# A change to a kernel

A Trainium2 kernel in raw Bass. Each change is traced through the code before it is run; then its result is given, and at the end why.

## The inputs

From the reference program:

~~~python
D_MODEL = 2048
BATCH = 1
SEQ = 256
DEPTH = 1
MEM_LEN = 256
MIX_W = D_MODEL
LRU_W = MIX_W // 4
LRU_BLOCKS = 4
LRU_CONV = 4
LRU_C = 8.0
ML_W = 3 * MIX_W // 8
ML_HEADS = 4
ML_DH = ML_W // ML_HEADS
ML_QKV_BLOCK = 4
ML_CONV = 4
ML_CHUNK = 128
MO_W = MIX_W - LRU_W - ML_W
MO_HEADS = 6
MO_DH = MO_W // MO_HEADS
MOBA_BLOCK = 256
MOBA_TOPK = 3
MOBA_Q_CHUNK = 16
XA_HEADS = 4
XA_DH = 128
XA_W = XA_HEADS * XA_DH
RMS_EPS = 1e-6
LN_EPS = 1e-5
NEG_INF = -1e30
SPLIT_SIZES = (LRU_W, LRU_W, ML_W, ML_W, ML_W, ML_HEADS, ML_HEADS, MO_W, MO_W, MO_W, MO_W)
IN_COLS = sum(SPLIT_SIZES)
SPLIT_POINTS = tuple(int(v) for v in np.cumsum(SPLIT_SIZES)[:-1])
DEPTH_2 = 2
GRID_W = 64
CTX_LEN = 256
N_MIXERS = 2
N_POOL_LAYERS = (DEPTH_2 + N_MIXERS - 1) // N_MIXERS
N_MLA_LAYERS = DEPTH_2 // N_MIXERS
POOL_WIDTH = D_MODEL
POOL_GROUPS = 4
POOL_GROUP_DIM = POOL_WIDTH // POOL_GROUPS
POOL_WINDOWS = (2, 4, 8, 16)
MLA_HEADS = 16
Q_LORA_RANK = 512
KV_LORA_RANK = 512
Q_BLOCK = 128
def setup_inputs(seed=0):
    out = dict(first_inputs(seed))
    for name, value in second_inputs(seed + 1).items():
        if name != "x":
            out[name + "_2"] = value
    return out
def setup_inputs(seed=0):
    import zlib
    import numpy as np
    out = dict(_drawn_inputs(seed))
    spreads = {}
    factors = {'mix_norm_g': 2.87,
     'lru_ba': 8.0,
     'lru_bx': 8.0,
     'ml_conv_b': 5.031,
     'ml_bi': 64.0,
     'ml_norm_g': 7.864,
     'xa_norm_g': 8.0,
     'mem_norm_g': 8.0,
     'ada_b_2': 3.274,
     'pool_b_grp_2': 8.0,
     'mla_q_norm_2': 3.429}
    for name, (base, spread) in spreads.items():
        noise = np.random.default_rng([zlib.crc32(name.encode()), seed]).standard_normal(out[name].shape)
        drawn = base * np.exp(spread * noise) if base else spread * noise
        out[name] = jnp.asarray(drawn.astype(out[name].dtype))
    for name, factor in factors.items():
        out[name] = (out[name] * factor).astype(out[name].dtype)
    return out
~~~

## The kernel

This version passes the check below. Parts that the changes do not touch are left out, as marked.

~~~python
from contextlib import ExitStack
import numpy as np
import concourse.bass as bass
from concourse import mybir
F32 = mybir.dt.float32
F32R = mybir.dt.float32r
ACT = mybir.ActivationFunctionType
ALU = mybir.AluOpType
AX = mybir.AxisListType
P = 128
T = 256
D = 2048
KD = D // P
GW = 512
KC = 4
# ... lines 16 to 18 left out
class Product:
    def __init__(self, name, w, chunks, groups, tiles, seqs, kind, k_groups=1, stride=GW, width=None, pack=None,
                 half=0, src="xs", dest=None, col0=0, korder=None, banks=8, first=None):
        self.name, self.w = name, w
        self.chunks = chunks
# ... lines 24 to 34 left out
        self.korder = korder or list(range(chunks))
# ... lines 36 to 40 left out
def plan(steps):
# ... lines 42 to 45 left out
    for p in steps:
        p.chunk0, p.tile0 = chunk, tile
# ... lines 48 to 50 left out
        chunk += p.chunks * p.groups
        tile += (p.tiles - 1) * p.groups
        p.bank, p.bank_wait = {}, {}
# ... lines 54 to 113 left out
class Steps:
# ... lines 115 to 117 left out
    def inc(self, ins, *key):
        self.done += 1
        assert self.order[key] == self.done, (key, self.order[key], self.done)
        ins.then_inc(self.sem, 1)
        if self.chain:
            self.chain.wait_ge(self.sem, self.done)
    def wait(self, eng, *key):
        eng.wait_ge(self.sem, self.order[key])
def build(nc, a, out):
# ... lines 127 to 154 left out
    mo = Product("mo", mw_out, 4, 4, 2, 1, "token", width=GW, banks=4)
    pool_chain = [pu[3], pu[2], pg[3], pu[1], pg[2], pu[0], pg[1], pgate[3], pg[0], pgate[2], pgate[1], pgate[0], po]
    products = [kv, win_a, win_b, win_c, mixa, mixo, xq, xo] + pool_chain + [cq, mg01, mg2, ckv, kr, mg3]
    for j in range(8):
# ... lines 159 to 164 stand in the diff
    ada.update({p: 1 for p in ukv[2:7]})
    SPARSE = {win_c: {divmod(c, 4): 2 for c in range(1, 24, 2)},
# ... lines 167 to 173 left out
    for p in products:
        for key in [(p.name, i, j) for i in range(p.groups) for j in range(p.chunks)]:
# ... lines 176 to 182 left out
    with ctx:
# ... lines 184 to 192 left out
        BIG = sb("big", [P, NB, T])
        BIGR = nc.alloc_sbuf_tensor_at("big_rounded", [P, NB, T], F32R, offset=nc.sbuf_base - NB * T * 4)
        XS_AT = nc.sbuf_base
        XS = sb("operand", [P, KD, 2, 2 * T], F32R)
        PS_AT = nc.sbuf_base
        PS = sb("operand_small", [P, KC, 2, 2 * T], F32R)
        XSF = nc.alloc_sbuf_tensor_at("scratch", [P, KD, 2, 2 * T], F32, offset=XS_AT)
        PSF = nc.alloc_sbuf_tensor_at("scratch_small", [P, KC, 2, 2 * T], F32, offset=PS_AT)
        RAW = sb("raw", [P, 2, KC, GW])
        HI = sb("w_high", [P, 2, KC, GW], F32R)
        LO = sb("w_low", [P, 2, KC, GW], F32R)
# ... lines 204 to 220 left out
        PB = [ctx.enter_context(nc.psum_tensor(f"bank{i}", [P, 512], F32)) for i in range(8)]
        raw_ready = [[sem(f"raw_ready{n}{h}") for h in range(2)] for n in range(2)]
        hi_ready, lo_ready, chunk_done, tile_done = sem("hi_ready"), sem("lo_ready"), sem("chunk_done"), sem("tile_done")
# ... lines 224 to 240 left out
            return XSF[:, n // 2, n % 2, T:2 * T]
        SMALL = PSF[:, :, :, :].rearrange("p k a t -> p (k a t)")
# ... lines 243 to 249 stand in the diff
                if c >= 2:
                    sp.wait_ge(lo_ready, 2 * (c - 2) + h + 1)
                row = (p.korder[j] * KC + 2 * h) * P
                src = p.w[row:row + 2 * P, cols].rearrange("(k p) n -> p k n", p=P)
                sp.dma_start(RAW[:, slot, 2 * h:2 * h + 2, 0:p.width], src).then_inc(raw_ready[slot][h], 16)
# ... lines 255 to 263 left out
        def sp_unit(sp, u):
            part, us = u % 8, u % 2
            if u >= 2 and in_strips(u - 2):
                sp.wait_ge(strips_done, (u - 2 - STRIP0) // 2 + 1)
            elif u >= 2:
                sp.wait_ge(ada_link, links(u - 1))
            layer, m = divmod(u // 8, 12)
            src = a["ada_w_2"][layer, 2 * part * P:2 * (part + 1) * P, GW * m:GW * (m + 1)]
            sp.dma_start(ARAW[:, us], src.rearrange("(k p) n -> p k n", p=P)).then_inc(unit_in(u)[0], 16)
# ... lines 273 to 284 left out
                return [lambda buf, raw, r=r: buf[:, :, 0:64] if raw else buf[:, :, 64 * r:64 * r + 64] for r in range(2)]
            return [lambda buf, raw: buf[:, :, 0:p.width]]
# ... lines 287 to 293 stand in the diff
                if c >= 2:
                    act.wait_ge(chunk_done, 2 * (c - 2) + h + 1)
                ks = slice(2 * h, 2 * h + 2)
                for view in packed(p):
# ... lines 298 to 304 stand in the diff
                ks = slice(2 * h, 2 * h + 2)
                for view in packed(p):
                    ins = nc.vector.tensor_sub(view(LO[:, slot, ks, :], False), view(RAW[:, slot, ks, :], True),
                                               view(HI[:, slot, ks, :], False).bitcast(F32))
                ins.then_inc(lo_ready, 1)
        def wait_tile(eng, p, i, n):
# ... lines 311 to 317 stand in the diff
                    return tile(p.dest[p.tiles * i + n])
                return BIG[:, p.dest[n]:p.dest[n] + 2, :].rearrange("p a t -> p (a t)")
# ... lines 320 to 334 left out
        def act_evac(act, p, i, only=None):
            for n in range(p.tiles) if only is None else [only]:
                if p.kind == "copy1":
                    wait_tile(act, p, i, n)
                    nc.scalar.activation(dest_ap(p, i, n), PB[p.bank[i, n]][:, 0:T], ACT.Copy).then_inc(act_freed, 1)
                elif p.kind == "copy2":
# ... lines 341 to 348 left out
                    nc.scalar.activation(d, src, ACT.Copy).then_inc(act_freed, 1)
                elif p.kind == "heads1" and n < 2:
                    wait_tile(act, p, i, n)
                    nc.scalar.activation(BIGR[:, p.dest[n], :], PB[p.bank[i, n]][:, 0:T], ACT.Copy).then_inc(heads_high, 1)
                elif p.kind == "keys2":
                    wait_tile(act, p, i, n)
                    if n % 2:
                        v0, v1 = p.dest[1] + n // 2, p.dest[3] + n // 2
                        nc.scalar.activation(BIG[:, v0:v1 + 1:v1 - v0, :].rearrange("p h (t d) -> p h t d", d=P),
                                             PB[p.bank[i, n]][:, :].rearrange("p (t h d) -> p h t d", t=2, h=2),
                                             ACT.Copy).then_inc(act_freed, 1)
                    else:
                        nc.scalar.activation(rounded(p.dest[n]), PB[p.bank[i, n]][:, :], ACT.Copy).then_inc(heads_high, 1)
# ... lines 362 to 368 left out
                elif p.kind == "gain2":
# ... lines 370 to 373 left out
                    for q in range(2):
                        nc.scalar.activation(d[:, q * T:(q + 1) * T], bank[:, q * T:(q + 1) * T], ACT.Copy,
# ... lines 376 to 389 left out
        def dve_evac(dve, p, i, only=None):
            for n in range(p.tiles) if only is None else [only]:
# ... lines 392 to 396 left out
                if p.kind == "heads1":
                    j, bank = uq.index(p), PB[p.bank[i, n]][:, 0:T]
# ... lines 399 to 404 left out
                if p.kind == "keys2":
                    j, h = ukv.index(p), n // 2
# ... lines 407 to 429 left out
        def dve_unit(dve, u):
            part, us = u % 8, u % 2
# ... lines 432 to 434 left out
            elif part == 0 and u >= 8:
# ... lines 436 to 438 left out
            for k in range(2):
                for v in range(sides):
                    if (part == 0 or u == STRIP1) and k == 0:
                        ins = nc.vector.tensor_scalar(own(v), ARAW[:, us, k], SC[:, v, 2 * part:2 * part + 1], None, ALU.mult)
                    else:
                        dve.wait_ge(ada_link, links(u) + sides * k + v + 1 - sides)
                        ins = nc.vector.scalar_tensor_tensor(own(v), ARAW[:, us, k],
                                                             SC[:, v, 2 * part + k:2 * part + k + 1], own(v),
# ... lines 447 to 464 left out
        def pe_strips(pe, u):
# ... lines 466 to 469 left out
            for q in range(4):
# ... lines 471 to 474 left out
                ins = pe.matmul(PB[4][32 * q:32 * q + 32, :], ZC[:, 2 * (w % 8) + k, 11 - m:43 - m], ARAW[:, w % 2, k, :],
                                start=False, stop=False, skip_group_check=True)
            ins.then_inc(strips_done, 1)
        def pe_ada(pe, b):
# ... lines 479 to 486 left out
            else:
                for g in range(4):
                    h, v = divmod(g, 2)
                    r, half = 12 * v + m, slice(T * h, T * h + T)
                    if b in (0, 12):
                        other = slice(T * (1 - h), T * (1 - h) + T)
                        pe.matmul(PB[4][32 * g:32 * g + 32, other], PICK[:, 32:64], ACC[:, v, other], start=True, stop=False,
                                  skip_group_check=True)
                    ins = pe.matmul(PB[4][32 * g:32 * g + 32, half], PICK[:, 31 - r:63 - r], ACC[:, v, half], start=b in (0, 12),
                                    stop=b in (11, 19), skip_group_check=True)
# ... lines 497 to 501 left out
        def act_rows(act, turn):
# ... lines 503 to 505 left out
            nc.scalar.activation(ROWS[turn], PB[4][:, :], ACT.Copy).then_inc(rows_moved, 1)
# ... lines 507 to 510 left out
        gate_dve = steps("gate_rows_dve", [(x, q) for q in range(4) for x in ("b", "g")])
        def pool_gate_rows(pool):
            pool.wait_ge(chunk_done, 2 * (mg3.chunk0 + mg3.chunks))
# ... lines 514 to 518 left out
        def dve_last_gates(dve, q):
# ... lines 520 to 522 left out
            gate_dve.inc(nc.vector.tensor_tensor(GATE[q], halves(PB[3][:, :]), GATE_BIAS[q], ALU.add), "b", q)
            gate_dve.inc(nc.vector.tensor_tensor(GATE[q], GATE[q], GATE_GAIN[q], ALU.mult), "g", q)
        def pe_rows(pe, turn):
            pe.wait_ge(rows_moved, turn + 1)
            for n in range(4):
                ins = pe.matmul(PB[TURN_BANK[turn]][:, 24 * n:24 * n + 24], ROWS[turn][:, n * P:(n + 1) * P], SUM4[:, :],
                                start=True, stop=True, skip_group_check=True)
# ... lines 530 to 533 left out
        def pe_block(pe, p, i, j, n, k):
            slot = (p.chunk0 + p.chunks * i + j) % 2
            bank = PB[p.bank[i, n]]
            kk = p.korder[j] * KC + k
            hi, lo = HI[:, slot, k, n * P:(n + 1) * P], LO[:, slot, k, n * P:(n + 1) * P]
            first, last = j == 0 and k == 0, j == p.chunks - 1 and k == KC - 1
# ... lines 540 to 554 left out
        def pe_bank(pe, p, i, n):
            if p.bank_wait[i, n]:
                pe.wait_ge(freed[p.bank_wait[i, n][0]], p.bank_wait[i, n][1])
        def pe_chunk(pe, p, i, j, slab=None):
            c = p.chunk0 + p.chunks * i + j
            for h in range(2):
                pe.wait_ge(lo_ready, 2 * c + h + 1)
                for n in range(p.tiles):
# ... lines 563 to 566 left out
                    if n == p.tiles - 1:
                        ins.then_inc(chunk_done, 1)
                    elif h == 1 and j == p.chunks - 1:
                        ins.then_inc(tile_done, 1)
# ... lines 571 to 577 left out
        def pe_half(pe, p, j, seq, tiles, last):
            c = p.chunk0 + j
            for h in range(2):
                pe.wait_ge(lo_ready, 2 * c + h + 1)
                for n in tiles:
                    if seq and h == 0 and j == 0:
                        pe_bank(pe, p, 0, n)
                    for k in (2 * h, 2 * h + 1):
                        slot, kk = c % 2, p.korder[j] * KC + k
# ... lines 587 to 591 left out
                if last and n == p.tiles - 1:
                    ins.then_inc(chunk_done, 1)
        def pe_tile(pe, p, n):
            if n == 0:
                pe.wait_ge(lo_ready, 2 * p.chunk0 + 1)
            pe_bank(pe, p, 0, n)
            for k in range(KC):
                if n == 0 and k == 2:
                    pe.wait_ge(lo_ready, 2 * p.chunk0 + 2)
                ins = pe_block(pe, p, 0, 0, n, k)
            if n == p.tiles - 1:
                ins.then_inc(chunk_done, 2)
            else:
                ins.then_inc(tile_done, 1)
        def pe_value_tile(pe, p, m):
            slot, n = p.chunk0 % 2, 2 * m + 1
# ... lines 608 to 615 left out
            if m:
                ins.then_inc(chunk_done, 2)
            else:
                ins.then_inc(tile_done, 1)
# ... lines 620 to 685 left out
        def load_rows(eng, rows, src, h, loaded):
            eng.dma_start(rows[:, h], src[h * P:(h + 1) * P, :]).then_inc(loaded[h], 16)
# ... lines 688 to 699 left out
        def act_norm_high(act, n, first=0, last=None):
            for k in range(first, n["nk"] if last is None else last):
                act.wait_ge(hf_ready, n["hf0"] + k + 1)
                if n["shift"] is None:
                    nc.scalar.activation(n["dst"](k, 0), hf_tile(n, k), ACT.Copy).then_inc(xh_ready, 1)
# ... lines 705 to 909 left out
        def sp_front(sp):
            def load(t0, src, q, loaded):
                sp.dma_start(four_of(t0, q), src[:, 4 * q:4 * q + 4, :]).then_inc(loaded[q], 16)
# ... lines 913 to 927 left out
        def stage_end(eng, me):
            stages[me] += 1
            eng.drain().then_inc(ends[me], 1)
            for other in ends:
                if other != me:
                    eng.wait_ge(ends[other], stages[me])
# ... lines 934 to 985 left out
        def dve_lru_scale(dve):
# ... lines 987 to 991 left out
            lru_dve.inc(v.scalar_tensor_tensor(sp4, spz, 2.0, spt, ALU.mult, ALU.add), "sp")
            lru_dve.wait(dve, "sp")
# ... lines 994 to 1046 left out
        def act_split(act, name, k, src, dst):
            nc.scalar.activation(dst, src, ACT.Copy).then_inc(split_hi, 1)
# ... lines 1049 to 1189 left out
        def pe_project(pe, i):
# ... lines 1191 to 1198 left out
            st.inc(pe.matmul(PB[6][:, T:T + P], UCT(i)[:, 0:P], BD(3 * i + 1), start=True, stop=True,
                             skip_group_check=True), "k", i)
# ... lines 1201 to 1227 left out
        def pe_states(pe, h):
# ... lines 1229 to 1232 left out
            for n, (t, r0, r1, off) in enumerate(segs(h)):
                w = WK(h)[:, off:off + r1 - r0]
                pe.matmul(bank[r0:r1, 256 * n:256 * n + DH], w, VTV[:, 0, DH * h:DH * (h + 1)], start=True, stop=True,
                          skip_group_check=True)
                ins = pe.matmul(bank[r0:r1, 256 * n + DH:256 * n + 193], w, ones[:, 0:1], start=True, stop=True,
                                skip_group_check=True)
# ... lines 1239 to 1272 left out
        def dve_keys(dve, h):
            mp_act.wait(dve, "kt", 5)
# ... lines 1275 to 1783 left out
                    act_split(act, "mo", h, tile(MZ[h]), mo_operand(h, 0))
# ... lines 1785 to 1787 left out
                    act_split(act, "mo", h, tile(MZ[h]), mo_operand(h, 0))
# ... lines 1789 to 1823 left out
                    dve_split(dve, "mo", h, tile(MZ[h]), mo_operand(h, 1), mo_operand(h, 0))
                output(5)
                for h in (4, 5):
                    dve_split(dve, "mo", h, tile(MZ[h]), mo_operand(h, 1), mo_operand(h, 0))
# ... lines 1828 to 1870 left out
        def pe_mixo(pe):
# ... lines 1872 to 1874 left out
            for c in range(8):
                i, j = divmod(c, 2)
                if c < 2:
                    pe.wait_ge(split_lo, splits["mo"] + (2, 6)[c])
# ... lines 1879 to 1893 left out
        def act_mixo(act):
# ... lines 1895 to 1903 left out
            act.wait_ge(split_lo, splits["mo"] + 6)
# ... lines 1905 to 1921 left out
            for j in range(4):
# ... lines 1923 to 1925 left out
                if j == 1:
                    act.wait_ge(chunk_done, 2 * (mixo.chunk0 + 8))
# ... lines 1928 to 2099 left out
        def act_pooled(act, g, n):
            pool_dve.wait(act, "p", g, n)
            if g < 3:
                act.wait_ge(chunk_done, 2 * (pg[g + 1].chunk0 + 1))
# ... lines 2104 to 2110 left out
        def act_gated(act, q):
            last = pg[0] if q == 3 else pgate[0]
            act.wait_ge(chunk_done, 2 * (last.chunk0 + last.chunks))
# ... lines 2114 to 2235 left out
        def pe_pools(pe):
            for p in pool_chain:
                ready = None
                if p in pg:
                    ready = lambda e, j, g=pg.index(p): e.wait_ge(split_lo, splits[f"pp{g}"] + 4)
# ... lines 2241 to 2282 left out
        def pe_po_half(pe, j, h, seqs):
            c = po.chunk0 + 4 * 3 + j
            pe.wait_ge(lo_ready, 2 * c + h + 1)
            for n in range(4):
                for k in (2 * h, 2 * h + 1):
                    slot, kk = c % 2, po.korder[j] * KC + k
# ... lines 2289 to 2302 left out
                if (j, h) == (3, 1) and seqs == (1,) and n < 3:
                    ins.then_inc(tile_done, 1)
            if seqs != (0,):
                ins.then_inc(chunk_done, 1)
# ... lines 2307 to 2328 left out
        def act_shift_columns(act, k0, k1):
            out_, shift = shift_of(k0, k1, 0)
            act.wait_ge(md, MODS1)
            act.wait_ge(chunk_done, 2 * (po.chunk0 + (14 if k0 >= 8 else 16)))
            nc.scalar.activation(out_, shift, ACT.Copy).then_inc(shift_high, 1)
        def dve_shift_columns(dve, k0, k1):
            out_, shift = shift_of(k0, k1, 1)
            dve.wait_ge(shift_high, 1 if k0 >= 8 else 2)
            nc.vector.tensor_sub(out_, shift, XS[:, k0:k1, 0, T:T + 2].bitcast(F32)).then_inc(shift_low, 1)
        def act_raw_operand(act, g):
            post_dve.wait(act, "x", g)
            for k in range(4 * (3 - g), 4 * (3 - g) + 4):
                nc.scalar.activation(XS[:, k, 0, 0:T], tile(k), ACT.Copy, scale=MODS[:, 0, k:k + 1]).then_inc(raw_high, 1)
# ... lines 2342 to 2362 left out
        def act_latents(act):
# ... lines 2364 to 2385 left out
            for j in range(4):
                act.wait_ge(chunk_done, 2 * (cq.chunk0 + j + 1))
# ... lines 2388 to 2532 left out
        def pe_latents(pe):
            xs = lambda n, k: pe.wait_ge(xs_ready, norms[n]["xs0"] + k)
            def sums(bank, src, c0=0):
                for k in range(4):
                    ins = pe.matmul(PB[bank][:, c0:c0 + T], ones[:, :], BIG[:, src + k, :], start=k == 0, stop=k == 3,
                                    skip_group_check=True)
                return ins
            def square_sums(q):
                post_act.wait(pe, "x", q)
                for k in range(4):
                    ins = pe.matmul(PB[5][:, 0:T], ones[:, :], SQX[q % 2][:, k, :], start=q == 0 and k == 0,
                                    stop=q == 3 and k == 3, skip_group_check=True)
# ... lines 2545 to 2547 left out
            post_pe.inc(pe.matmul(PB[5][:, 0:T], ones[:, :], ACC2[:, 0:T], start=True, stop=True, skip_group_check=True), "ry")
# ... lines 2549 to 2560 left out
            for i in range(2):
                for j in range(4):
# ... lines 2563 to 2565 left out
                    if (i, j) == (0, 2):
                        po_dve.wait(pe, "sc", 3)
                        post_act.wait(pe, "rx")
                        post_pe.inc(pe.matmul(PB[5][:, T:2 * T], ones[:, :], ACC2[:, T:2 * T], start=True, stop=True,
                                              skip_group_check=True), "ryc")
# ... lines 2571 to 2582 left out
            pe.matmul(PB[5][:, 0:T], ones[:, :], tile(64), start=True, stop=True, skip_group_check=True)
            post_pe.inc(pe.matmul(PB[5][:, T:2 * T], ones[:, :], tile(68), start=True, stop=True, skip_group_check=True), "kv")
            post_pe.inc(pe.matmul(PB[4][:, 0:T], ones[:, :], tile(16), start=True, stop=True, skip_group_check=True), "cq")
# ... lines 2586 to 2597 left out
        q_low = lambda j, h: XS[:, 12 + 2 * (j % 2), h, 0:T]
        k_low = lambda h: XS[:, 15, :, 0:T] if h == 0 else BIGR[:, 47:65:17, :]
        q_rope = lambda j, h: XS[:, 13, h, 0:T] if j < 7 else BIGR[:, 44 + h, :]
        rope_in = sem("rope_in")
        OT = BIG[:, 65:67, :]
        PP = [BIG[:, 20 + 2 * h:22 + 2 * h, :].rearrange("p a t -> p (a t)") for h in range(2)]
        PPT = [BIG[:, 24 + 2 * h:26 + 2 * h, :].rearrange("p a t -> p (a t)") for h in range(2)]
        mla_scale = float(192) ** -0.5
        def order(first, *parts):
            names = list(first)
            for j in range(10):
                for back, part in parts:
                    if 0 <= j - back <= 7:
                        names += [(n[0], j - back) + n[1:] for n in part]
            return names
        la_pe = steps("latent_pe", order([("kr",)], (2, [("o", 3)]),
                      (1, [("s", 0), ("s", 1), ("t", 0), ("o", 0), ("s", 2), ("t", 1), ("o", 1), ("s", 3)]),
                      (1, [("t", 2)]), (0, [("rot",)]), (1, [("o", 2), ("t", 3)])))
        la_act = steps("latent_act", order([], (2, [("hi",)]), (1, [("e", 0), ("e", 1),
                       ("pt", 0), ("e", 2), ("pt", 1), ("e", 3), ("pt", 2), ("pt", 3)])))
        la_dve = steps("latent_dve", order([("kr1",), ("kr2",), ("kr3",), ("kh",), ("kl",)], (2, [("o", 3)]),
# ... lines 2619 to 2622 left out
        def dve_rope(dve, x, turned_x, names, key):
            v, st = nc.vector, la_dve
# ... lines 2625 to 2627 left out
            st.inc(v.tensor_tensor(x, x, RTMP, ALU.add), names[2], *key)
        q_of = lambda j: Q_SETS[j % 2]
# ... lines 2630 to 2635 stand in the diff
                bank = PB[5 + u % 2]
                if u >= 2:
                    la_act.wait(pe, "e", a, u - 2)
                elif u == 0:
# ... lines 2640 to 2645 stand in the diff
                pe.matmul(halves(bank[:, :]), q_hi, k_low(h), start=False, stop=False)
                pe.matmul(bank[:, :], q_lo, k_hi, start=False, stop=False)
                pe.matmul(bank[:, :], q_rope(a, h)[:, rows_], KRH, start=False, stop=False)
                la_pe.inc(pe.matmul(bank[:, :], q_rope(a, h)[:, rows_], KRL, start=False, stop=True), "s", a, u)
            def turn_rope(j):
# ... lines 2651 to 2653 left out
                else:
                    la_dve.wait(pe, "kr1")
                la_pe.inc(pe.matmul(PB[5][:, 0:T], ROT, tile(q_of(j)[2]), start=True, stop=True), "rot", j)
            def probs(a, u):
                la_dve.wait(pe, "nr", a, u)
# ... lines 2659 to 2662 left out
                for kt in range(4):
                    ins = pe.transpose(PB[7][:, kt * P:(kt + 1) * P], PP[u % 2][:, kt * P:(kt + 1) * P], ident[:, :])
                la_pe.inc(ins, "t", a, u)
# ... lines 2666 to 2676 stand in the diff
                products_on, a = j < 8, j - 1
                att = 0 <= a < 8
                def beside_last(c):
                    if j == 8:
                        pe_tokens(pe, 0, c)
                def product(p, n):
                    if products_on:
                        if p is ukv and n == 3 and j and j % 2 == 0:
                            gate_dve.wait(pe, "b", j // 2 - 1)
                        if p is ukv and n % 2:
                            pe_value_tile(pe, p[j], n // 2)
# ... lines 2688 to 2693 stand in the diff
                    pe.wait_ge(dve_freed, ukv[a].free0 + 2)
                    if a % 2:
# ... lines 2696 to 2716 left out
                    scores(a, 3)
                    probs(a, 2)
# ... lines 2719 to 2724 stand in the diff
        def act_pairs(act):
            s = nc.scalar.activation
            def exponentials(a, u):
                m = AST[:, 2 * (u % 2):2 * (u % 2) + 2]
                la_dve.wait(act, "nm", a, u)
                b, w = before(a, u, 2)
# ... lines 2731 to 2734 left out
            def transposed(a, u):
                la_pe.wait(act, "t", a, u)
                b, w = before(a, u, 2)
                if b >= 0:
                    la_pe.wait(act, "o", b, w)
                la_act.inc(s(PPT[u % 2], PB[7][:, :], ACT.Copy), "pt", a, u)
            act_high(act, ukv[0], 0, 0)
# ... lines 2742 to 2752 stand in the diff
                if att:
                    exponentials(a, 0)
                if j < 8:
                    act_high(act, uq[j + 1] if j < 7 else mo, 0, 0)
                if j == 8:
                    act_high(act, mo, 0, 2)
# ... lines 2759 to 2767 left out
                    exponentials(a, 2)
                    transposed(a, 1)
# ... lines 2770 to 2776 stand in the diff
                if j < 8:
                    act_evac(act, ukv[j], 0, 3)
# ... lines 2779 to 2782 left out
                if j == 7:
                    act_high(act, mo, 0, 1)
        def dve_pairs(dve):
            v, st = nc.vector, la_dve
# ... lines 2787 to 2794 left out
                st.inc(v.reciprocal(m[:, 1:2], m[:, 1:2]), "rs", a, u)
                st.inc(v.tensor_scalar(PP[u % 2], PP[u % 2], m[:, 1:2], None, ALU.mult), "nr", a, u)
# ... lines 2797 to 2803 stand in the diff
                if n < len(mine):
                    dve_unit(dve, mine[n])
# ... lines 2806 to 2817 left out
            def low_out(b):
                la_act.wait(dve, "hi", b)
                st.inc(v.tensor_sub(XS[:, 2 * b:2 * b + 2, 1, 0:T], OT, XS[:, 2 * b:2 * b + 2, 0, 0:T].bitcast(F32)), "lo", b)
            def rope_keys():
# ... lines 2822 to 2824 left out
                la_dve.wait(dve, "kr3")
                la_dve.inc(v.tensor_copy(KRH, KRT), "kh")
                la_dve.wait(dve, "kh")
                la_dve.inc(v.tensor_sub(KRL, KRT, KRH.bitcast(F32)), "kl")
            dve_low(dve, ukv[0], 0, 0)
            for j in range(10):
                a = j - 1
                att, on = 0 <= a < 8, j < 8
                if j >= 2:
# ... lines 2834 to 2840 stand in the diff
                if att:
                    maxima(a, 0)
# ... lines 2843 to 2851 left out
                if j < 8:
                    dve_low(dve, uq[j + 1] if j < 7 else mo, 0, 0)
                if j == 8:
                    dve_low(dve, mo, 0, 2)
# ... lines 2856 to 2866 left out
                if att:
                    probs(a, 2)
# ... lines 2869 to 2875 stand in the diff
                    dve_evac(dve, ukv[j], 0, 2)
# ... lines 2877 to 2880 left out
                if att:
# ... lines 2882 to 2887 stand in the diff
                    if j < 7:
                        dve_low(dve, ukv[j + 1], 0, 0)
                    else:
                        dve_low(dve, mo, 0, 1)
        def sp_pairs(sp):
            sp_chunk(sp, uq[0], 0, 0)
            sp_chunk(sp, ukv[0], 0, 0)
            for j in range(8):
                sp_chunk(sp, uq[j + 1] if j < 7 else mo, 0, 0)
                if j < 7:
                    sp_chunk(sp, ukv[j + 1], 0, 0)
                else:
                    sp_chunk(sp, mo, 0, 1)
        out_ready = sem("out_ready")
        XT = BIG[:, 16:32, :].rearrange("p (a k) t -> p a (k t)", a=2)
        YT = BIG[:, 48:64, :].rearrange("p (a k) t -> p a (k t)", a=2)
        piece = lambda n: (n // 2, n % 2, slice(GW * (n // 2), GW * (n // 2 + 1)))
# ... lines 2905 to 2907 left out
        xt_pe = steps("x_turned_pe", [("t", n) for n in range(8)])
        xt_act = steps("x_turned_act", [("c", n) for n in range(8)])
# ... lines 2910 to 2947 stand in the diff
                xt_act.wait(pe, "c", n - 4)
            for m in range(4):
                ins = pe.transpose(PB[4 + n % 4][:, m * P:(m + 1) * P], BIG[:, 4 * k4 + m, h * P:(h + 1) * P], ident[:, :])
            xt_pe.inc(ins, "t", n)
        def act_squares(act, i, h):
            wait_tile(act, mo, i, h)
# ... lines 2954 to 2971 stand in the diff
                end_dve.wait(act, "s", h)
                end_act.inc(s(RT[:, h:h + 1], RT[:, h:h + 1], ACT.Sqrt, bias=EPS, scale=1.0 / D), "r", h)
        def dve_by_gates(dve, i, h):
            end_act.wait(dve, "q", i, h)
            cols = slice(GW * i, GW * (i + 1))
# ... lines 2977 to 2989 stand in the diff
                dve_by_gates(dve, 3, h)
                end_act.wait(dve, "r", h)
                end_dve.inc(v.reciprocal(RT[:, h:h + 1], RT[:, h:h + 1]), "r", h)
                dve.wait_ge(dve_freed, mo.free0 + 7 + h)
                for i in range(4):
                    cols = slice(GW * i, GW * (i + 1))
                    xt_act.wait(dve, "c", 2 * i + h)
# ... lines 2997 to 3008 stand in the diff
                sp.wait_ge(out_ready, n + 1)
                sp.dma_start(out[0, h * P:(h + 1) * P, cols], XT[:, h, cols]).then_inc(out_done, 16)
            sp.wait_ge(out_done, 16 * 8)
        STAGES = ["front", "middle", "mixo", "cross", "xo", "latents",
                  "pairs", "mo"]
        def run(eng, me, stage_fn):
            for name in STAGES:
                stage_fn[name](eng)
                if name not in ("front", "middle", "mixo","cross", "xo", "latents", "pairs", "mo"):
                    stage_end(eng, me)
        @block.sync
        def _(sp):
            sp_front(sp)
            sp_product(sp, win_c)
            for p in [mixa, mixo, xq, xo] + pool_chain + [cq, mg01, mg2, ckv, kr, mg3]:
# ... lines 3024 to 3030 stand in the diff
            pool.dma_start(gb[0:4, 0:1], a["ml_bi"].rearrange("l h -> h l")).then_inc(gb_in, 16)
# ... lines 3032 to 3038 left out
        def _(act):
# ... lines 3040 to 3042 left out
            stages_ = dict(front=act_front, middle=act_middle, mixo=act_mixo,
                           cross=act_cross, xo=act_xo, latents=act_latents, pairs=act_pairs, mo=act_mo)
            run(act, "act", stages_)
        @block.vector
        def _(dve):
# ... lines 3048 to 3050 left out
            stages_ = dict(front=dve_front, middle=dve_middle,
                           mixo=dve_mixo, cross=dve_cross, xo=dve_xo, latents=dve_latents, pairs=dve_pairs,
                           mo=dve_mo)
            run(dve, "dve", stages_)
        @block.tensor
        def _(pe):
            stages_ = dict(front=pe_front, middle=pe_middle, mixo=pe_mixo,
                           cross=pe_cross, xo=pe_xo, latents=pe_latents, pairs=pe_pairs, mo=pe_mo)
            run(pe, "pe", stages_)
def constants():
# ... lines 3061 to 3065 left out
    axis, part, f = (p % 64) // 32, (p % 32) // 16, p % 16
    ang = pos[axis, :] * freqs[f].astype(np.float32)[:, None]
    rot = np.zeros((P, P), np.float32)
    partner = np.where(part == 0, p + 16, p - 16)
    rot[partner, p] = np.where(part == 0, -1.0, 1.0)
# ... lines 3071 to 3104 left out
~~~

## The check

Each version is built for the chip and then run in the instruction-level simulator with its race detector on. The run must end, and the outputs must be finite and agree with the reference within bounds. A version can fail by a data race, a semaphore race, a deadlock, NaN or inf, wrong values, a read of memory that it has not written, or a refusal by the build. The simulator fills memory that was never written with NaN and refuses most reads of bytes that still belong to an earlier tile.

## Change 1, to the kernel above

~~~diff
--- before.py
+++ after.py
@@ -159,6 +159,9 @@
         products += [uq[j], ukv[j]]
     products += [mo]
     plan(products)
+    MO_ORDER = [(0, 0), (0, 1), (0, 2), (1, 0), (1, 1), (0, 3), (1, 2), (1, 3)] + [(i, j) for i in (2, 3) for j in range(4)]
+    def chunk_of(p, i, j):
+        return p.chunk0 + (MO_ORDER.index((i, j)) if p is mo else p.chunks * i + j)
     ada = {win_a: 1, po: 2}
     ada.update({p: 1 for p in pu})
     ada.update({p: 2 for p in pg + pgate + uq[1:]})
@@ -243,7 +246,7 @@
         blockmask, mlmask = spare(19)[:, 0:P], spare(19)[:, P:2 * P]
         block = ctx.enter_context(nc.Block())
         def sp_chunk(sp, p, i, j):
-            c = p.chunk0 + p.chunks * i + j
+            c = chunk_of(p, i, j)
             slot = c % 2
             cols = slice(p.col0 + p.stride * i, p.col0 + p.stride * i + p.width)
             for h in range(2):
@@ -287,7 +290,7 @@
         def rounded(t):
             return BIGR[:, t:t + 2, :].rearrange("p a t -> p (a t)")
         def act_high(act, p, i, j):
-            c = p.chunk0 + p.chunks * i + j
+            c = chunk_of(p, i, j)
             slot = c % 2
             for h in range(2):
                 act.wait_ge(raw_ready[slot][h], 16 * (c // 2 + 1))
@@ -298,7 +301,7 @@
                     ins = nc.scalar.activation(view(HI[:, slot, ks, :], False), view(RAW[:, slot, ks, :], True), ACT.Copy)
                 ins.then_inc(hi_ready, 1)
         def dve_low(dve, p, i, j):
-            c = p.chunk0 + p.chunks * i + j
+            c = chunk_of(p, i, j)
             slot = c % 2
             for h in range(2):
                 dve.wait_ge(hi_ready, 2 * c + h + 1)
@@ -311,7 +314,7 @@
             if n < p.tiles - 1:
                 eng.wait_ge(tile_done, p.tile0 + n + 1 + (p.tiles - 1) * i)
             else:
-                eng.wait_ge(chunk_done, 2 * (p.chunk0 + p.chunks + p.chunks * i))
+                eng.wait_ge(chunk_done, 2 * (chunk_of(p, i, p.chunks - 1) + 1))
         def dest_ap(p, i, n):
             if isinstance(p.dest, list):
                 if p.seqs == 1:
@@ -2630,6 +2633,7 @@
         wide = lambda t: BIG[:, t:t + 2, :].rearrange("p a t -> p (a t)")
         v_of = lambda j, h: wide(KV_SETS[j % 2][2 * h + 1]).rearrange("p (k d) -> p k d", d=P)
         before = lambda j, u, n: divmod(4 * j + u - n, 4)
+        out_bank = lambda u: PB[6] if u == 3 else PB[4]
         def pe_pairs(pe):
             def scores(a, u):
                 h, qt = u // 2, u % 2
@@ -2640,6 +2644,7 @@
                     la_dve.wait(pe, "ql", a, 1)
                 elif a:
                     la_act.wait(pe, "e", a - 1, 3)
+                    la_dve.wait(pe, "o", a - 1, 3)
                 rows_ = slice(qt * P, (qt + 1) * P)
                 q_hi, q_lo, k_hi = BIGR[:, q_of(a)[h], rows_], q_low(a, h)[:, rows_], rounded(KV_SETS[a % 2][2 * h])
                 pe.matmul(bank[:, :], q_hi, k_hi, start=True, stop=False)
@@ -2666,11 +2671,12 @@
             def output(a, u):
                 la_act.wait(pe, "pt", a, u)
                 pe.wait_ge(act_freed, ukv[a].free_act0 + 2)
-                b, w = before(a, u, 1)
-                if b >= 0:
-                    la_dve.wait(pe, "o", b, w)
+                if u in (1, 2):
+                    la_dve.wait(pe, "o", a, u - 1)
+                elif u == 0 and a:
+                    la_dve.wait(pe, "o", a - 1, 2)
                 for kt in range(4):
-                    ins = pe.matmul(PB[4][:, 0:P], v_of(a, u // 2)[:, kt, :], PPT[u % 2][:, kt * P:(kt + 1) * P],
+                    ins = pe.matmul(out_bank(u)[:, 0:P], v_of(a, u // 2)[:, kt, :], PPT[u % 2][:, kt * P:(kt + 1) * P],
                                     start=kt == 0, stop=kt == 3)
                 la_pe.inc(ins, "o", a, u)
             for j in range(10):
@@ -2688,6 +2694,8 @@
                         else:
                             pe_tile(pe, p[j], n)
                 product(uq, 0)
+                if j == 9:
+                    pe_token_half(pe, 1, 0, 1)
                 if j >= 2:
                     output(j - 2, 3)
                 if att:
@@ -2719,6 +2727,8 @@
                 if products_on:
                     turn_rope(j)
                 product(ukv, 3)
+                if j == 8:
+                    pe_token_half(pe, 1, 0, 0)
                 if att:
                     output(a, 2)
                     probs(a, 3)
@@ -2742,11 +2752,11 @@
             for j in range(10):
                 a = j - 1
                 att = 0 <= a < 8
-                if j == 9:
-                    act_high(act, mo, 1, 0)
                 if j >= 2:
                     la_dve.wait(act, "o", j - 2, 3)
                     la_act.inc(s(XS[:, 2 * j - 4:2 * j - 2, 0, 0:T], OT, ACT.Copy), "hi", j - 2)
+                if j == 9:
+                    act_high(act, mo, 0, 3)
                 if j < 8:
                     act_evac(act, uq[j], 0, 0)
                     act_evac(act, uq[j], 0, 1)
@@ -2770,7 +2780,8 @@
                 if j < 8:
                     act_evac(act, ukv[j], 0, 2)
                 if j == 8:
-                    act_high(act, mo, 0, 3)
+                    act_high(act, mo, 1, 0)
+                    act_high(act, mo, 1, 1)
                 if att:
                     exponentials(a, 3)
                     transposed(a, 2)
@@ -2797,7 +2808,7 @@
             def output(a, u):
                 h, qt = u // 2, u % 2
                 la_pe.wait(dve, "o", a, u)
-                st.inc(v.tensor_tensor(OT[:, h, qt * P:(qt + 1) * P], PB[4][:, 0:P],
+                st.inc(v.tensor_tensor(OT[:, h, qt * P:(qt + 1) * P], out_bank(u)[:, 0:P],
                                        BIG[:, GATES[2 * a + h], qt * P:(qt + 1) * P], ALU.mult), "o", a, u)
             def unit(j, n):
                 mine = UNITS[uq[j].name, 0, 0] + UNITS[ukv[j].name, 0, 0]
@@ -2834,7 +2845,7 @@
                     output(j - 2, 3)
                 if j == 9:
                     low_out(j - 2)
-                    dve_low(dve, mo, 1, 0)
+                    dve_low(dve, mo, 0, 3)
                 if on:
                     dve_evac(dve, uq[j], 0, 0)
                     dve_evac(dve, uq[j], 0, 1)
@@ -2869,7 +2880,7 @@
                 if on:
                     unit(j, 0)
                 if j == 8:
-                    dve_low(dve, mo, 0, 3)
+                    dve_low(dve, mo, 1, 0)
                 if att:
                     output(a, 1)
                 if on:
@@ -2882,6 +2893,8 @@
                     probs(a, 3)
                 if on:
                     rope(j)
+                if j == 8:
+                    dve_low(dve, mo, 1, 1)
                 if att:
                     output(a, 2)
                 if on:
@@ -2910,38 +2923,39 @@
         end_act = steps("end_act", [("q", i, h) for i in range(3) for h in range(2)] + [("spark",)]
                         + [(x, *y) for h in range(2) for x, y in (("q", (3, h)), ("r", (h,)))])
         end_dve = steps("end_dve", [(x, h) for h in range(2) for x in ("s", "r")])
+        def pe_token_part(pe, i, j, h, n):
+            slot = chunk_of(mo, i, j) % 2
+            if j == 0 and h == 0:
+                pe_bank(pe, mo, i, n)
+                if (i, n) == (1, 1):
+                    gate_dve.wait(pe, "b", 3)
+            bank = PB[mo.bank[i, n]][:, :]
+            for k in (2 * h, 2 * h + 1):
+                x = XS[:, KC * j + k, :, n * P:(n + 1) * P]
+                pe.matmul(bank, x[:, 0, :], HI[:, slot, k, :], start=j == 0 and k == 0, stop=False, skip_group_check=True)
+                pe.matmul(bank, x[:, 0, :], LO[:, slot, k, :], start=False, stop=False, skip_group_check=True)
+                ins = pe.matmul(bank, x[:, 1, :], HI[:, slot, k, :], start=False, stop=j == 3 and k == 3,
+                                skip_group_check=True)
+            return ins
+        def pe_token_half(pe, i, j, h):
+            pe.wait_ge(lo_ready, 2 * chunk_of(mo, i, j) + h + 1)
+            ins = pe_token_part(pe, i, j, h, 0)
+            if h == 1 and j == 3:
+                ins.then_inc(tile_done, 1)
+            pe_token_part(pe, i, j, h, 1).then_inc(chunk_done, 1)
         def pe_tokens(pe, i, j):
-            c = mo.chunk0 + 4 * i + j
-            slot, end = c % 2, (i, j) == (3, 3)
-            def part(h, n):
-                if j == 0 and h == 0:
-                    pe_bank(pe, mo, i, n)
-                    if (i, n) == (1, 1):
-                        gate_dve.wait(pe, "b", 3)
-                bank = PB[mo.bank[i, n]][:, :]
-                for k in (2 * h, 2 * h + 1):
-                    x = XS[:, KC * j + k, :, n * P:(n + 1) * P]
-                    pe.matmul(bank, x[:, 0, :], HI[:, slot, k, :], start=j == 0 and k == 0, stop=False, skip_group_check=True)
-                    pe.matmul(bank, x[:, 0, :], LO[:, slot, k, :], start=False, stop=False, skip_group_check=True)
-                    ins = pe.matmul(bank, x[:, 1, :], HI[:, slot, k, :], start=False, stop=j == 3 and k == 3,
-                                    skip_group_check=True)
-                return ins
-            if end:
-                for n in range(2):
-                    for h in range(2):
-                        pe.wait_ge(lo_ready, 2 * c + h + 1)
-                        ins = part(h, n)
-                    if n:
-                        ins.then_inc(chunk_done, 2)
-                    else:
-                        ins.then_inc(tile_done, 1)
+            if (i, j) != (3, 3):
+                for h in range(2):
+                    pe_token_half(pe, i, j, h)
                 return
-            for h in range(2):
-                pe.wait_ge(lo_ready, 2 * c + h + 1)
-                ins = part(h, 0)
-                if h == 1 and j == 3:
+            for n in range(2):
+                for h in range(2):
+                    pe.wait_ge(lo_ready, 2 * chunk_of(mo, i, j) + h + 1)
+                    ins = pe_token_part(pe, i, j, h, n)
+                if n:
+                    ins.then_inc(chunk_done, 2)
+                else:
                     ins.then_inc(tile_done, 1)
-                part(h, 1).then_inc(chunk_done, 1)
         def pe_turn_x(pe, n):
             k4, h, _ = piece(n)
             if n >= 4:
@@ -2954,18 +2968,15 @@
             end_act.inc(nc.scalar.activation(UNUSED, PB[mo.bank[i, h]][:, :], ACT.Square, accum_out=SQS[:, h, i:i + 1]), "q", i, h)
         def act_mo(act):
             s = nc.scalar.activation
-            for i in range(4):
-                for j in range(4):
-                    c = 4 * i + j
-                    if c >= 5:
-                        act_high(act, mo, i, j)
-                    if j == 0 and i:
-                        for h in range(2):
-                            act_squares(act, i - 1, h)
-                    if 6 <= c <= 13:
-                        n = c - 6
-                        xt_pe.wait(act, "t", n)
-                        xt_act.inc(s(XT[:, n % 2, piece(n)[2]], PB[4 + n % 4][:, :], ACT.Copy), "c", n)
+            for c in range(6, 16):
+                act_high(act, mo, *MO_ORDER[c])
+                if c in (7, 8, 12):
+                    for h in range(2):
+                        act_squares(act, (7, 8, 12).index(c), h)
+                if 7 <= c <= 14:
+                    n = c - 7
+                    xt_pe.wait(act, "t", n)
+                    xt_act.inc(s(XT[:, n % 2, piece(n)[2]], PB[4 + n % 4][:, :], ACT.Copy), "c", n)
             end_act.inc(s(SPARK, EPS, ACT.Sqrt), "spark")
             for h in range(2):
                 act_squares(act, 3, h)
@@ -2977,13 +2988,11 @@
             nc.vector.tensor_tensor(halves(YT[:, h, cols]), halves(PB[mo.bank[i, h]][:, :]), GATE[i], ALU.mult).then_inc(dve_freed, 1)
         def dve_mo(dve):
             v = nc.vector
-            for i in range(4):
-                for j in range(4):
-                    if 4 * i + j >= 5:
-                        dve_low(dve, mo, i, j)
-                    if j == 0 and i:
-                        for h in range(2):
-                            dve_by_gates(dve, i - 1, h)
+            for c in range(6, 16):
+                dve_low(dve, mo, *MO_ORDER[c])
+                if c in (7, 8, 12):
+                    for h in range(2):
+                        dve_by_gates(dve, (7, 8, 12).index(c), h)
             for h in range(2):
                 end_act.wait(dve, "q", 3, h)
                 end_dve.inc(v.tensor_reduce(RT[:, h:h + 1], SQS[:, h, :], AX.X, ALU.add), "s", h)
@@ -2997,12 +3006,13 @@
                     v.scalar_tensor_tensor(XT[:, h, cols], YT[:, h, cols], RT[:, h:h + 1], XT[:, h, cols],
                                            ALU.mult, ALU.add).then_inc(out_ready, 1)
         def pe_mo(pe):
+            pe_tokens(pe, *MO_ORDER[4])
             la_act.wait(pe, "hi", 7)
             la_dve.wait(pe, "lo", 7)
-            for c in range(3, 16):
-                pe_tokens(pe, *divmod(c, 4))
-                if 4 <= c <= 11:
-                    pe_turn_x(pe, c - 4)
+            for c in range(5, 16):
+                pe_tokens(pe, *MO_ORDER[c])
+                if 5 <= c <= 12:
+                    pe_turn_x(pe, c - 5)
         def sp_out(sp):
             for n in range(8):
                 h, cols = n // 4, slice(GW * (n % 4), GW * (n % 4 + 1))
@@ -3024,7 +3034,7 @@
                 sp_product(sp, p)
             sp_pairs(sp)
             for c in range(2, 16):
-                sp_chunk(sp, mo, *divmod(c, 4))
+                sp_chunk(sp, mo, *MO_ORDER[c])
             sp_out(sp)
         @block.gpsimd
         def _(pool):
~~~

### Trace

1. Hunks in order.
 - `MO_ORDER`, `chunk_of`: new serial numbers for mo's 16 chunks.
 - `sp_chunk`, `act_high`, `dve_low`, `wait_tile`: numbers now come from `chunk_of`; RAW/HI/LO slots, raw_ready, hi_ready, lo_ready, chunk_done.
 - `out_bank`: attention output u=3 moves from PB[4] to PB[6].
 - `scores`: one added wait at u=1. PE `output`: new waits and bank.
 - `pe_pairs`: halves of mo (1,0) at j=8 and j=9.
 - `act_pairs`, `dve_pairs`: (1,0) and (1,1) split at j=8, (0,3) at j=9; DVE `output` reads `out_bank(u)`.
 - `pe_tokens` divided into part, half and whole.
 - `act_mo`, `dve_mo`, `pe_mo`, the SP tail: loops over MO_ORDER, evacuations at c=7, 8, 12, turns shifted by one.

2. Numbering. MO_ORDER gives (0,0)=0, (0,1)=1, (0,2)=2, (1,0)=3, (1,1)=4, (0,3)=5, (1,2)=6, (1,3)=7, then 8 to 15 for groups 2 and 3. All 16 pairs occur once. For other products `chunk_of` is the old expression, and `chunk_of(p, i, p.chunks - 1) + 1` equals the old `p.chunk0 + p.chunks + p.chunks * i`.

3. Does each engine follow the same order?
 - SP: 0 and 1 in `sp_pairs`, then `for c in range(2, 16)` over MO_ORDER.
 - ACT: 0 and 1 at j=7, 2 at j=8, then `act_high(act, mo, 1, 0)` and `(1, 1)` = 3 and 4, `(0, 3)` = 5 at j=9, then 6 to 15.
 - DVE: 0 and 1 at j=7, 2, 3, 4 at j=8, 5 at j=9, then 6 to 15.
 - PE: `beside_last` takes group 0's early chunks in left-out lines. The old `pe_mo` began at 3, so these are 0 to 2. Then the halves of 3, `MO_ORDER[4]`, and 5 to 15.
 The counting semaphores therefore still count by serial number.

4. chunk_done. `pe_token_half` ends with `pe_token_part(pe, i, j, h, 1).then_inc(chunk_done, 1)`, two per chunk; the (3,3) branch gives 2 at n=1. For 5, act_high waits for 2*3+1 and 2*3+2 relative to mo.chunk0: the two halves of (1,0). tile_done rises at j=3, h=1, n=0 for groups 0, 1, 2, 3 at serials 5, 7, 11, 15, so `wait_tile` with `(p.tiles - 1) * i` still names the right group. For n=1 it waits for 12, 16, 24, 32 past the base. The Trainium skill says matmuls complete in program order, so a count stands for all before it.

5. Does the j=8 work form a circle? ACT before exponentials(7,3): act_high of 4 waits for chunk_done of serial 2. PE runs serial 2 ahead of `product(ukv, 3)`, because the printed tail after it is only the new half, `output(a, 2)` and `probs(a, 3)`. Up to there PE needs at most e(7,1) for scores(7,3), nr(7,2) for probs(7,2) and pt(7,1). ACT issues `exponentials(a, 2)` and `transposed(a, 1)` before the new act_high, and DVE issues `probs(a, 2)` before `dve_low(dve, mo, 1, 0)`. Serial 2's own HI and LO are made earlier in j=8. No circle.

6. Next, `pe_token_half(pe, 1, 0, 0)` needs lo_ready of 3, half 0. DVE's dve_low of 3 needs act_high of 3, which waits for its raw_ready and for serial 1's chunk_done. DVE then does output(7,1), already produced on PE, and `probs(a, 3)`, which needs e(7,3); ACT reaches it after act_high of 4, which step 5 shows to proceed. dve_low of 4 follows before DVE's output(7,2). PE's output(7,2) needs o(7,1) and pt(7,2), both ahead of any wait on PE's later work. Closed.

7. The half also calls `pe_bank(pe, mo, 1, n)` and `gate_dve.wait(pe, "b", 3)`, now at j=8. The bank table is left out. Earlier holders among uq and ukv are evacuated in iterations j<8 by the printed guards, so their freeing needs nothing later. For the gate, the existing code waits `"b", j // 2 - 1` before ukv tile 3 at j=2, 4, 6. The new wait comes at the same point of j=8, for b3. The DVE line that issues b3 is not printed; the printed j=8 tail after dve_low of 3 holds no gate outside `if on`. No printed line puts b3 behind PE's output(7,2).

8. j=9. PE: half 1 of (1,0), then output(7,3). Half 1's LO was made at j=8. ACT waits for o(7,3), writes hi 7, and only then asks for serial 3's chunk_done. If act_high of 5 stood first it would still be satisfied; the new order also lets hi 7 go early. DVE does output(7,3), low_out, dve_low of 5. `pe_mo` begins with (1,1), whose LO exists, then waits for hi 7 and lo 7. No circle.

9. Does an early token chunk read XS not yet written? (1,0) reads tiles 0 to 3 and (1,1) tiles 4 to 7. PE already read these for (0,0) and (0,1). Tiles 12 to 15, where q_low, q_rope, k_low and hi 6/7 live, are read by (0,3) only, after `la_act.wait(pe, "hi", 7)` and `la_dve.wait(pe, "lo", 7)`.

10. PB[6] for output u=3. Previous content: scores(a,3). PE waits for pt(a,3), which follows e(a,3) in la_act's order, and e follows nm, so both readers have finished. Next writer: scores(a+1,1), now behind `la_dve.wait(pe, "o", a - 1, 3)`. DVE issues output(j-2,3) at the top of iteration j, needing only PE's o(j-2,3), which precedes scores. scores(a,3) comes later still. After the last pair, turn n=2 writes PB[6]; hi 7 waited for o(7,3). No collision remains there.

11. PB[4] now carries u=0, 1, 2. u=1 and 2 wait for o(a,u-1); u=0 waits for o(a-1,2), the true last reader. Turn n=0 into PB[4] is after hi 7, hence after o(7,2). The open accumulations of mo (1,*) stay in their banks while PB[4], PB[6] and PB[7] are written. The Trainium skill states that first_mm clears bits only in the bank it writes, so half 1's `start=False` still adds.

12. Slots. HI/LO slot of c is rewritten after chunk_done of c-2; SP reloads RAW after lo_ready of c-2. The pair (3, 5) shares a slot: half 0's tiles k=0,1 may be replaced after count 7, half 1's after 8, matching `ks`. Closed.

13. mo loop. At c=7 ACT squares group 0 (done at 5), then copies turn 0, issued by PE after serial 5. At c=8 squares of group 1 need serial 7; LO of 7 exists by then. PE serial 8 needs group 0's dve_freed from DVE at c=7, which needs q(0,h). At c=12 group 2 needs serial 11. PE turn n=4 (c=9) needs copy 0 (ACT c=7); turn 7 (c=12) needs copy 3 (ACT c=10, whose act_high waits for serial 8). The eight copies run at c=7 to 14. The end_act order q(0), q(1), q(2), spark holds.

14. XT overlays BIG 16 to 31 with PP and PPT. The first copy follows turn 0, itself after hi 7, after o(7,3), so PPT and the gates are no longer read. YT writes at c=7 come after all scores. Closed.

15. The riskiest new access is output u=3 in PB[6], shared with scores; `la_dve.wait(pe, "o", a - 1, 3)` and the pt wait close it. Next is the earlier wait for the gate and bank at j=8, partly resting on lines not printed. No fault was found, so the forecast is a pass.

Verdict before the run: it passes the check (chance of passing: 86 in 100).

### Result

The version passed the check. It also gave the right result on a Trainium2 chip.

## Why change 1 passed

A near version failed with a data race:

~~~text
PsumBankConflict: PSUM bank conflict (core 0): DVE READ(bank4) and the earlier PE WRITE(bank4) both use PSUM bank 4, partitions 0-31, and nothing orders them: the earlier instruction is PE instruction #8705 and engine DVE is only synchronized with PE instructions through #8685.
Prior Instruction I-18549 :  PE Matmult out=[dt.float32@bank4_set+384:[[512, 128], [1, 128]]] in=[dt.float32@big_set+7040:[[19968, 128], [1, 128]], dt.float32@big_set+10112:[[19968, 128], [1, 128]]] start_tensor_calc=False stop_tensor_calc=True tile_size=(128, 128) tile_position=(0, 0)  update:S[latent_pe]++1
[cut]
~~~

From that version to this one:

~~~diff
--- before.py
+++ after.py
@@ -2634,4 +2634,5 @@
         v_of = lambda j, h: wide(KV_SETS[j % 2][2 * h + 1]).rearrange("p (k d) -> p k d", d=P)
         before = lambda j, u, n: divmod(4 * j + u - n, 4)
+        out_bank = lambda u: PB[6] if u == 3 else PB[4]
         def pe_pairs(pe):
             def scores(a, u):
@@ -2644,4 +2645,5 @@
                 elif a:
                     la_act.wait(pe, "e", a - 1, 3)
+                    la_dve.wait(pe, "o", a - 1, 3)
                 rows_ = slice(qt * P, (qt + 1) * P)
                 q_hi, q_lo, k_hi = BIGR[:, q_of(a)[h], rows_], q_low(a, h)[:, rows_], rounded(KV_SETS[a % 2][2 * h])
@@ -2670,9 +2672,11 @@
                 la_act.wait(pe, "pt", a, u)
                 pe.wait_ge(act_freed, ukv[a].free_act0 + 2)
-                if a:
-                    la_dve.wait(pe, "o", a - 1, u)
+                if u in (1, 2):
+                    la_dve.wait(pe, "o", a, u - 1)
+                elif u == 0 and a:
+                    la_dve.wait(pe, "o", a - 1, 2)
                 for kt in range(4):
-                    ins = pe.matmul(PB[4][:, u * P:(u + 1) * P], v_of(a, u // 2)[:, kt, :], PPT[u % 2][:, kt * P:(kt + 1) * P],
-                                    start=kt == 0, stop=kt == 3, skip_group_check=True)
+                    ins = pe.matmul(out_bank(u)[:, 0:P], v_of(a, u // 2)[:, kt, :], PPT[u % 2][:, kt * P:(kt + 1) * P],
+                                    start=kt == 0, stop=kt == 3)
                 la_pe.inc(ins, "o", a, u)
             for j in range(10):
@@ -2805,5 +2809,5 @@
                 h, qt = u // 2, u % 2
                 la_pe.wait(dve, "o", a, u)
-                st.inc(v.tensor_tensor(OT[:, h, qt * P:(qt + 1) * P], PB[4][:, u * P:(u + 1) * P],
+                st.inc(v.tensor_tensor(OT[:, h, qt * P:(qt + 1) * P], out_bank(u)[:, 0:P],
                                        BIG[:, GATES[2 * a + h], qt * P:(qt + 1) * P], ALU.mult), "o", a, u)
             def unit(j, n):
~~~

The place that could break most easily is the attention output bank. The near version put all four outputs in PB[4], at columns `u * P`, and of DVE's output reads PE `output` waited only for `"o", a - 1, u`, the earlier reader of the same columns. Nothing made output u=3 wait until DVE had read u=2. The message shows a PE write at bank4 offset 384, which is u=3, unordered with a DVE read of bank 4; that read is likely `output(a, 2)`. The Trainium skill gives the rule: two engines may not touch one bank and quadrant at once, disjoint columns included.

Here `la_dve.wait(pe, "o", a, u - 1)` for u=1 and 2, and `la_dve.wait(pe, "o", a - 1, 2)` for u=0, put DVE's read before the next PE write of PB[4]. Output u=3 goes to PB[6], so PE need not wait there for o(a,2).

PB[6] also holds scores of u=1 and 3. PE's wait for pt(a,3) follows e(a,3), so those scores have been read. The added `la_dve.wait(pe, "o", a - 1, 3)` in `scores` keeps the next pair's u=1 scores behind DVE's read of output u=3. No run shows that wait removed.

The trace in hindsight. Steps 10 and 11 decided it. Step 11 names the waits for o(a,u-1) and o(a-1,2) that guard PB[4], which the near version's `output` lacked. The write in the message, u=3, is cured by its move to PB[6], and step 10 closes that new use.

One step is false. Step 9 says tiles 12 to 15 are "read by (0,3) only". With `XS[:, KC * j + k` every j=3 chunk reads them: (0,3), (1,3), (2,3) and (3,3). All four follow the waits for hi 7 and lo 7, so the conclusion stands.

Step 7 rested on the left-out bank table and gate lines, step 5 partly on left-out places for chunk 2. The pass settles that no deadlock arises there, in particular from the wait for b3 at j=8.

To carry over. When successive PE outputs read by VectorE share a PSUM bank and quadrant, check that each PE write waits for the last VectorE read before it of that bank and quadrant, not just of its own columns, unless the VectorE reads wait for all those writes. When one output moves to another bank, check that bank's previous readers and next writer too.
